# MoE expert weight chunks split between the sync and scalar DMA queues, with a new hand-over after the overflow pass

A Trainium2 kernel in raw Bass, reviewed for correctness before it was run.

## The reference

~~~python
import math
import jax, jax.numpy as jnp
from jax import lax
import numpy as np
D_MODEL = 1024
BATCH = 1
SEQ = 256
DEPTH = 2
HEAD_DIM = 64
ROPE_THETA = 10000.0
EPS = 1e-6
SWA_WIDTH = D_MODEL // 2
SWA_Q_HEADS = SWA_WIDTH // HEAD_DIM
SWA_KV_HEADS = SWA_Q_HEADS // 4
SWA_GROUP = SWA_Q_HEADS // SWA_KV_HEADS
WINDOW = 128
BLOCK = 128
DIFF_V_DIM = 2 * HEAD_DIM
DIFF_WIDTH = D_MODEL - SWA_WIDTH
DIFF_HEADS = DIFF_WIDTH // DIFF_V_DIM
MIX_WIDTH = SWA_WIDTH + DIFF_WIDTH
COL_QA = SWA_Q_HEADS * HEAD_DIM
COL_KA = SWA_KV_HEADS * HEAD_DIM
COL_VA = SWA_KV_HEADS * HEAD_DIM
COL_QD = DIFF_HEADS * 2 * HEAD_DIM
COL_KD = DIFF_HEADS * 2 * HEAD_DIM
COL_VD = DIFF_HEADS * DIFF_V_DIM
IN_COLS = COL_QA + COL_KA + COL_VA + COL_QD + COL_KD + COL_VD
SPLITS = [COL_QA, COL_QA + COL_KA, COL_QA + COL_KA + COL_VA,
          COL_QA + COL_KA + COL_VA + COL_QD,
          COL_QA + COL_KA + COL_VA + COL_QD + COL_KD]
D_FF = 3584
N_EXPERTS = 8
TOP_K = 2
MOE_ROWS = 256
N_DENSE = (DEPTH + 1) // 2
N_MOE = DEPTH // 2
N_MOD = 6
kernel_name = "hybrid_swa_sink_diffattn_moe_adaln_encoder"
def rms_norm(x, g):
    xf = x.astype(jnp.float32)
    y = xf * lax.rsqrt(jnp.mean(xf * xf, axis=-1, keepdims=True) + EPS)
    return (y * g.astype(jnp.float32)).astype(x.dtype)
def rope_tables(positions):
    inv = 1.0 / (ROPE_THETA ** (jnp.arange(0, HEAD_DIM, 2, dtype=jnp.float32) / HEAD_DIM))
    ang = positions.astype(jnp.float32)[..., None] * inv
    return jnp.cos(ang)[:, :, None, :], jnp.sin(ang)[:, :, None, :]
def apply_rope(t, cos, sin):
    t1, t2 = jnp.split(t.astype(jnp.float32), 2, axis=-1)
    return jnp.concatenate([t1 * cos - t2 * sin, t2 * cos + t1 * sin], axis=-1).astype(t.dtype)
def window_attention(q, k, v, sink):
    B, S = q.shape[0], q.shape[1]
    nb = S // BLOCK
    qb = q.reshape(B, nb, BLOCK, SWA_KV_HEADS, SWA_GROUP, HEAD_DIM)
    def band(t):
        tb = t.reshape(B, nb, BLOCK, SWA_KV_HEADS, HEAD_DIM)
        tp = jnp.pad(tb, ((0, 0), (1, 1), (0, 0), (0, 0), (0, 0)))
        return jnp.concatenate([tp[:, :-2], tp[:, 1:-1], tp[:, 2:]], axis=2)
    kb, vb = band(k), band(v)
    q_pos = jnp.arange(S).reshape(nb, BLOCK)
    k_pos = (jnp.arange(nb)[:, None] - 1) * BLOCK + jnp.arange(3 * BLOCK)[None, :]
    kp = k_pos[:, None, :]
    valid = (jnp.abs(q_pos[:, :, None] - kp) <= WINDOW) & (kp >= 0) & (kp < S)
    s = jnp.einsum('bnqhgd,bnkhd->bnhgqk', qb, kb,
                   preferred_element_type=jnp.float32) * (HEAD_DIM ** -0.5)
    s = jnp.where(valid[None, :, None, None], s, -jnp.inf)
    sk = sink.astype(jnp.float32).reshape(1, 1, SWA_KV_HEADS, SWA_GROUP, 1, 1)
    m = jnp.maximum(s.max(axis=-1, keepdims=True), sk)
    p = jnp.exp(s - m)
    p = p / (p.sum(axis=-1, keepdims=True) + jnp.exp(sk - m))
    o = jnp.einsum('bnhgqk,bnkhd->bnqhgd', p.astype(v.dtype), vb)
    return o.reshape(B, S, SWA_WIDTH)
def diff_attention(q, k, v, lam, subln_g, lambda_init):
    B, S = q.shape[0], q.shape[1]
    nb = S // BLOCK
    qb = jnp.moveaxis(q.reshape(B, nb, BLOCK, DIFF_HEADS, 2, HEAD_DIM), 1, 0)
    def one_block(q_blk):
        s = jnp.einsum('bqhcd,bkhcd->bhcqk', q_blk, k,
                       preferred_element_type=jnp.float32) * (HEAD_DIM ** -0.5)
        p = jax.nn.softmax(s, axis=-1)
        a = p[:, :, 0] - lam * p[:, :, 1]
        return jnp.einsum('bhqk,bkhe->bqhe', a.astype(v.dtype), v)
    o = lax.map(one_block, qb)
    o = jnp.moveaxis(o, 0, 1).reshape(B, S, DIFF_HEADS, DIFF_V_DIM)
    o = rms_norm(o, subln_g) * (1.0 - lambda_init)
    return o.reshape(B, S, DIFF_WIDTH)
def token_mixer(h, cos, sin, w_in, w_out, sink, lq1, lk1, lq2, lk2, subln_g, lambda_init):
    B, S = h.shape[0], h.shape[1]
    proj = h @ w_in
    qa, ka, va, qd, kd, vd = jnp.split(proj, SPLITS, axis=-1)
    qa = apply_rope(qa.reshape(B, S, SWA_Q_HEADS, HEAD_DIM), cos, sin)
    ka = apply_rope(ka.reshape(B, S, SWA_KV_HEADS, HEAD_DIM), cos, sin)
    va = va.reshape(B, S, SWA_KV_HEADS, HEAD_DIM)
    qd = apply_rope(qd.reshape(B, S, 2 * DIFF_HEADS, HEAD_DIM), cos, sin).reshape(B, S, DIFF_HEADS, 2, HEAD_DIM)
    kd = apply_rope(kd.reshape(B, S, 2 * DIFF_HEADS, HEAD_DIM), cos, sin).reshape(B, S, DIFF_HEADS, 2, HEAD_DIM)
    vd = vd.reshape(B, S, DIFF_HEADS, DIFF_V_DIM)
    lam = (jnp.exp(jnp.sum(lq1.astype(jnp.float32) * lk1.astype(jnp.float32)))
           - jnp.exp(jnp.sum(lq2.astype(jnp.float32) * lk2.astype(jnp.float32))) + lambda_init)
    ya = window_attention(qa, ka, va, sink)
    yd = diff_attention(qd, kd, vd, lam, subln_g, lambda_init)
    return jnp.concatenate([ya, yd], axis=-1) @ w_out
def swiglu(h, w_gate, w_up, w_down):
    return (jax.nn.silu(h @ w_gate) * (h @ w_up)) @ w_down
def moe_swiglu(h, router_w, w_gate, w_up, w_down):
    B, S, D = h.shape
    xt = h.reshape(-1, D)
    N = xt.shape[0]
    logits = jnp.dot(xt, router_w, preferred_element_type=jnp.float32)
    top_val, top_idx = lax.top_k(logits, TOP_K)
    top_w = jax.nn.softmax(top_val, axis=-1)
    flat_e = top_idx.reshape(-1)
    flat_tok = jnp.repeat(jnp.arange(N, dtype=jnp.int32), TOP_K)
    flat_w = top_w.reshape(-1)
    order = jnp.argsort(flat_e)
    sorted_e = flat_e[order]
    counts = jnp.bincount(flat_e, length=N_EXPERTS)
    starts = jnp.cumsum(counts) - counts
    padded = (counts + MOE_ROWS - 1) // MOE_ROWS * MOE_ROWS
    pad_ends = jnp.cumsum(padded)
    pad_starts = pad_ends - padded
    dest = pad_starts[sorted_e] + jnp.arange(N * TOP_K) - starts[sorted_e]
    P = (N * TOP_K + MOE_ROWS - 1) // MOE_ROWS * MOE_ROWS + N_EXPERTS * MOE_ROWS
    n_chunks = P // MOE_ROWS
    buf_tok = jnp.full((P,), N, jnp.int32).at[dest].set(flat_tok[order])
    buf_w = jnp.zeros((P,), jnp.float32).at[dest].set(flat_w[order])
    chunk_e = jnp.minimum(jnp.searchsorted(pad_ends, jnp.arange(n_chunks) * MOE_ROWS, side='right'),
                          N_EXPERTS - 1)
    xs = xt[jnp.minimum(buf_tok, N - 1)].reshape(n_chunks, MOE_ROWS, D)
    def expert_block(args):
        xc, e = args
        return swiglu(xc, w_gate[e], w_up[e], w_down[e])
    ys = lax.map(expert_block, (xs, chunk_e)).reshape(P, D)
    out = jnp.zeros((N, D), ys.dtype).at[buf_tok].add(ys * buf_w[:, None].astype(ys.dtype), mode='drop')
    return out.reshape(B, S, D)
def setup_inputs(seed: int = 0) -> dict:
    key = jax.random.key(seed)
    ks = jax.random.split(key, 24)
    f32 = jnp.float32
    nrm = lambda k, shape, s: jax.random.normal(k, shape, f32) * s
    D, F, E = D_MODEL, D_FF, N_EXPERTS
    return {
        "x": nrm(ks[0], (BATCH, SEQ, D), 1.0),
        "c": nrm(ks[1], (BATCH, D), 1.0),
        "positions": jnp.broadcast_to(jnp.arange(SEQ, dtype=jnp.int32)[None, :], (BATCH, SEQ)),
        "ada_w": nrm(ks[2], (DEPTH, D, N_MOD * D), D ** -0.5),
        "ada_b": nrm(ks[3], (DEPTH, N_MOD * D), 0.02),
        "norm_mix_g": 1.0 + nrm(ks[4], (DEPTH, D), 0.02),
        "norm_ffn_g": 1.0 + nrm(ks[5], (DEPTH, D), 0.02),
        "w_in": nrm(ks[6], (DEPTH, D, IN_COLS), D ** -0.5),
        "w_out": nrm(ks[7], (DEPTH, MIX_WIDTH, D), MIX_WIDTH ** -0.5),
        "sink": nrm(ks[8], (DEPTH, SWA_Q_HEADS), 0.5),
        "lam_q1": nrm(ks[9], (DEPTH, HEAD_DIM), 0.1),
        "lam_k1": nrm(ks[10], (DEPTH, HEAD_DIM), 0.1),
        "lam_q2": nrm(ks[11], (DEPTH, HEAD_DIM), 0.1),
        "lam_k2": nrm(ks[12], (DEPTH, HEAD_DIM), 0.1),
        "subln_g": 1.0 + nrm(ks[13], (DEPTH, DIFF_V_DIM), 0.02),
        "ffn_w_gate": nrm(ks[14], (N_DENSE, D, F), D ** -0.5),
        "ffn_w_up": nrm(ks[15], (N_DENSE, D, F), D ** -0.5),
        "ffn_w_down": nrm(ks[16], (N_DENSE, F, D), F ** -0.5),
        "router_w": nrm(ks[17], (N_MOE, D, E), D ** -0.5),
        "moe_w_gate": nrm(ks[18], (N_MOE, E, D, F), D ** -0.5),
        "moe_w_up": nrm(ks[19], (N_MOE, E, D, F), D ** -0.5),
        "moe_w_down": nrm(ks[20], (N_MOE, E, F, D), F ** -0.5),
        "final_g": 1.0 + nrm(ks[21], (D,), 0.02),
    }
def reference(x, c, positions, ada_w, ada_b, norm_mix_g, norm_ffn_g, w_in, w_out, sink,
              lam_q1, lam_k1, lam_q2, lam_k2, subln_g, ffn_w_gate, ffn_w_up, ffn_w_down,
              router_w, moe_w_gate, moe_w_up, moe_w_down, final_g):
    cos, sin = rope_tables(positions)
    c_act = jax.nn.silu(c)
    for layer in range(DEPTH):
        mod = c_act @ ada_w[layer] + ada_b[layer]
        sh_m, sc_m, g_m, sh_f, sc_f, g_f = [t[:, None, :] for t in jnp.split(mod, N_MOD, axis=-1)]
        lambda_init = 0.8 - 0.6 * math.exp(-0.3 * layer)
        h = rms_norm(x, norm_mix_g[layer]) * (1.0 + sc_m) + sh_m
        x = x + g_m * token_mixer(h, cos, sin, w_in[layer], w_out[layer], sink[layer],
                                  lam_q1[layer], lam_k1[layer], lam_q2[layer], lam_k2[layer],
                                  subln_g[layer], lambda_init)
        h = rms_norm(x, norm_ffn_g[layer]) * (1.0 + sc_f) + sh_f
        if layer % 2 == 0:
            i = layer // 2
            y = swiglu(h, ffn_w_gate[i], ffn_w_up[i], ffn_w_down[i])
        else:
            i = layer // 2
            y = moe_swiglu(h, router_w[i], moe_w_gate[i], moe_w_up[i], moe_w_down[i])
        x = x + g_f * y
    return rms_norm(x, final_g)
_drawn_inputs = setup_inputs
def setup_inputs(seed=0):
    import zlib
    import numpy as np
    out = dict(_drawn_inputs(seed))
    spreads = {}
    factors = {'norm_mix_g': 2.72,
     'sink': 64.0,
     'lam_q1': 4.274,
     'lam_q2': 2.974,
     'subln_g': 3.343,
     'final_g': 7.581}
    for name, (base, spread) in spreads.items():
        noise = np.random.default_rng([zlib.crc32(name.encode()), seed]).standard_normal(out[name].shape)
        drawn = base * np.exp(spread * noise) if base else spread * noise
        out[name] = __import__('jax').numpy.asarray(drawn.astype(out[name].dtype))
    for name, factor in factors.items():
        out[name] = (out[name] * factor).astype(out[name].dtype)
    return out
~~~

## The kernel before

This version passed the check below.

Parts that the change does not touch are left out, as marked.

~~~python
import collections
import math
from contextlib import ExitStack
import numpy as np
import concourse.bass as bass
from concourse import mybir
ALU = mybir.AluOpType
ACT = mybir.ActivationFunctionType
AX_X = mybir.AxisListType.X
F32 = mybir.dt.float32
F32R = mybir.dt.float32r
I32 = mybir.dt.int32
U32 = mybir.dt.uint32
P = 128
D = 1024
SEQ = 256
DEPTH = 2
NT = SEQ // P
KD = D // P
HEAD = 64
HALF = HEAD // 2
EPS = 1e-6
N_WIN = 8
N_DIFF = 4
WIN_WIDTH = 512
IN_COLS = 2304
D_FF = 3584
BLOCK = 512
NB = D_FF // BLOCK
HB = BLOCK // 2
N_EXP = 8
MAX_OVER = 5
SCALE = HEAD ** -0.5
MASKED = -1e30
ROUNDER = 12582912.0
TWO_PI_PARTS = (6.28125, 0.0019350051879882812, 3.0199159819567e-07)
CH = 4096
PART = CH // 2
PARTS = 6
IN_CHUNKS = 5
OUT_CHUNKS = 2
ADA_CHUNKS = 12
RING = 3
SPARE = (RING, RING + 1)
ADA_FIRST = 4
ADA_LATER = [[(0, n) for n in range(ADA_FIRST, ADA_CHUNKS)], [(1, n) for n in range(8, ADA_CHUNKS)]]
ADA_STEP = [[0, 1, 2, 3, 4, 5, 6, 7], [0, 1, 2, 3]]
ADA_BLOCKS = (1, 2, 3, 4)
ADA_SLOTS = (1, 2)
# ... lines 50 to 55 left out
IN_PARTS, OUT_PARTS = 2 * IN_CHUNKS, 2 * OUT_CHUNKS
IN_BASE = [0, IN_PARTS + OUT_PARTS + NB * PARTS]
OUT_BASE = [b + IN_PARTS for b in IN_BASE]
FF_BASE = [b + OUT_PARTS for b in OUT_BASE]
UNITS = 16
PAIRS = UNITS // 2
IN_ORDER = [(0, 0), (1, 0), (0, 1), (1, 1)] + [(c, t) for c in range(2, IN_CHUNKS) for t in range(NT)]
IN_BANK = [0, 1, 2, 3, 4, 5, 6, 7, 0, 1]
OUT_ORDER = [(0, 0), (1, 0), (0, 1), (1, 1)]
OUT_BANK = {(0, 0): 2, (1, 0): 4, (0, 1): 3, (1, 1): 5}
VECS = 7 * KD
LEAD = [(s, a) for s in range(2) for a in (1, 0)]
LEAD_BANK = [(0, 1), (4, 6)]
LEAD_UNITS = [0, 2, 1, 3]
LOGIT_BANK = (4, 6)
TURNS = 2 * NT
TURN_BANK = [[4, 5, 6, 7], [4, 5, 6, 7], [0, 1, 2, 3]]
NPH = 2
WIDE = (2048, 1536)
COL = (512, 384)
HU = 256
KINDS = ("gate", "up", "down")
CHUNKS = KD
DOWN_RUNS = (((0, 4),), ((0, 3),))
SHORT_RUNS = (((0, 2), (2, 2)), ((0, 2), (2, 1)))
J = [sum(r for _, r in runs) for runs in DOWN_RUNS]
BLOCKS = 4
LANE = CH * 4
LANES = 9
RING_BYTES = LANES * LANE
EARLY = 4
LOADED = 24
SLOT_RANK = (0, 5, 1, 6, 3, 7, 2, 4)
SLOT_PASSES = ("A", "X", "ABX", "X", "AX", "X", "AB", "A")
GROUPS = ((0,), (1,), (2, 3), (4,), (5, 6), (7,))
OVER_PASSES = "AB"
PASS_ROWS = {"A": 64, "B": 64, "X": 32}
SLOT_CAP = [sum(PASS_ROWS[c] for c in passes) for passes in SLOT_PASSES]
SLOT_BASE = [sum(SLOT_CAP[:s]) for s in range(N_EXP)]
OVER_BASE = sum(SLOT_CAP)
OVER_CAP = 128
LAST = N_EXP - 1
GROUP_OF = [j for j, group in enumerate(GROUPS) for s in group]
GROUP_CAP = [sum(SLOT_CAP[s] for s in group) for group in GROUPS]
GROUP_BASE = [SLOT_BASE[group[0]] for group in GROUPS]
MOST = max(GROUP_CAP)
GROUP_AT = [0, max(GROUP_CAP[0::2])]
ROWS_WIDE = GROUP_AT[1] + max(GROUP_CAP[1::2])
UNIT_BANKS = {"A": (0, 1), "B": (2, 3), "X": (4,)}
DOWN_AT = ({"A": (5, 0)}, {"X": (7, 0)}, {"A": (5, 0), "B": (6, 0), "X": (7, 0)}, {"X": (7, HU)},
           {"A": (5, 0), "X": (7, 0)}, {"X": (7, 0)}, {"A": (5, 0), "B": (6, 0)}, {"A": (5, 0)})
SHARES_BANK = (3,)
DOWN_FREE = (0, 0, 2, 0, 4, 5, 5, 7)
OVER_DOWN_AT = {"A": (5, 0), "B": (6, 0)}
GATHER_BANKS = ((2,), (0, 1, 2, 3), (0, 1), (2, 3, 6), (4,))
FIRST_GATHER = (2, 3, 6, 7)
OVER_GATHER = (2, 3)
STEPS = [(s, n) for group in GROUPS for n in range(NPH) for s in group]
# ... lines 114 to 130 left out
LAST_DOWN = tuple(range(0, CHUNKS, 2)) + tuple(range(1, CHUNKS, 2))
def chunk_order():
    order = []
    for s, n in STEPS:
        for part, kind in enumerate(("gate", "up")):
            order += [(kind, s, n, i) for i in range(CHUNKS)]
            for t, m in step_before(s, n):
                half = down_count(t, m) // 2
                order += [("down", t, m, i) for i in range(half * part, half * part + half)]
        if (s, n) == STEPS[-1]:
            order += [("down", s, n, i) for i in LAST_DOWN]
    return order
def chunk_bytes(kind, s, n, i):
    runs = runs_of(s, n)
    return 4 * (runs[i % len(runs)][1] * D if kind == "down" else WIDE[n])
Place = collections.namedtuple("Place", "g at free lanes")
def plan_chunks():
    top, lanes, held, plan = 0, 0, [], {}
    for g, chunk in enumerate(chunk_order()):
        size = chunk_bytes(*chunk)
        at = top if top + size <= RING_BYTES else 0
        top = at + size
        prior = [h for h, first, last in held if first < top and at < last]
        held = [h for h in held if not prior or h[0] > max(prior)] + [(g, at, top)]
        fresh = range(lanes, max(lanes, -(-top // LANE)))
        lanes = max(lanes, -(-top // LANE))
        assert len(held) <= LOADED and (not prior or max(prior) >= g - LOADED)
        plan[chunk] = Place(g, at // 4, max(prior) if prior else None, fresh)
    return plan
CHUNK_PLAN = plan_chunks()
N_CHUNKS = len(CHUNK_PLAN)
UNITS_BEFORE = [sum(len(units_of(SLOT_PASSES[s])) for s, _ in STEPS[:p]) for p in range(len(STEPS))]
def bank_copied(s, n, bank):
    p = STEPS.index((s, n))
    for q in range(p - 1, -1, -1):
        banks = [UNIT_BANKS[c][b] for c, b in turn_order(SLOT_PASSES[STEPS[q][0]])]
        if bank in banks:
            return UNITS_BEFORE[q] + banks.index(bank) + 1
    return 0
OVER_ORDER = ([(kind, 0, i) for kind in ("gate", "up") for i in range(CHUNKS)]
              + [("gate", 1, i) for i in range(CHUNKS)] + [("down", 0, i) for i in range(0, 4)]
              + [("up", 1, i) for i in range(CHUNKS)] + [("down", 0, i) for i in range(4, CHUNKS)]
              + [("down", 1, i) for i in range(CHUNKS)])
OVER_CHUNKS = len(OVER_ORDER)
OVER_RING = 8
ADD_AT = {(1, 1): 0, (3, 0): 1, (4, 0): 2, (5, 0): 3, (6, 0): 4, (LAST, 1): 5}
ADD_SLOTS = ((0,), (1,), (2,), (3,), (4,), (5, 6), (LAST,))
ADD_BANKS = ((5, 6, 5, 6), (0, 1, 2, 3), (2, 3, 5, 6), (0, 1, 2, 3), (4, 5, 6, 4), (2, 3, 6, 7))
ADD_QUARTERS = ((0, 2), (1, 3))
TOGETHER = len(ADD_BANKS) - 1
OVER_AT = (1, 1)
OVER_CHUNK = ("down", *step_before(*OVER_AT)[0], 0)
ROW_IDS = [(s, c) for s in range(N_EXP) for c in SLOT_PASSES[s]]
LAST_BANK = (2, 3, 6, 7)
ROPE_GROUPS = [[(0, 8, 0)], [(0, 2, 4), (256, 4, 6)], [(0, 8, 8)], [(0, 4, 12)], []]
V_GROUPS = [[], [(128, 128, 0)], [], [(256, 256, 128)], [(0, 256, 384)]]
QK_TILES = 14
# ... lines 188 to 191 left out
class MainSlot:
# ... lines 193 to 203 left out
    def turned_half(self, c, n):
        return int(c == "B" or (self.s, n) == (LAST, NPH - 1))
    def runs(self, n):
        return runs_of(self.s, n)
    def buffer(self, *chunk):
        return CHUNK_PLAN[(chunk[0], self.s, *chunk[1:])].g % LOADED
    def at_word(self, *chunk):
        return CHUNK_PLAN[(chunk[0], self.s, *chunk[1:])].at
    def loaded(self, *chunk):
        return 16 * (CHUNK_PLAN[(chunk[0], self.s, *chunk[1:])].g // LOADED + 1)
    def used(self, *chunk):
        return CHUNK_PLAN[(chunk[0], self.s, *chunk[1:])].g + 1
class OverSlot:
# ... lines 217 to 229 left out
    def turned_half(self, c, n):
        return int(c == "B")
    def runs(self, n):
        return SHORT_RUNS[n]
    def buffer(self, *chunk):
        return OVER_ORDER.index(chunk) % OVER_RING
    def at_word(self, *chunk):
        return self.buffer(*chunk) * (CH // 2)
    def loaded(self, *chunk):
        p = OVER_ORDER.index(chunk)
        per = len(range(p % OVER_RING, OVER_CHUNKS, OVER_RING))
        return self.s * (16 * per) + 16 * (p // OVER_RING + 1)
    def used(self, *chunk):
        return self.s * OVER_CHUNKS + (OVER_ORDER.index(chunk) + 1)
def tiles_of(n):
# ... lines 245 to 285 left out
def build(nc, x_in, c_in, positions, inv_freq, ada_w, ada_b, mix_g, ffn_g, w_in, w_out, sink,
# ... lines 287 to 289 left out
    with ExitStack() as ctx:
# ... lines 291 to 302 left out
        W = [place(f"weights{i}", [P, CH], F32, lane(j)) for i, j in enumerate((0, 1, 4))]
# ... lines 304 to 334 left out
        E = place("E", [P, 2, 4, SEQ], F32, at + 5120)
        tmp = place("tmp", [P, 2, 512], F32, at + 9216)
        tmp_row = place("tmp_row", [P, 2, 512], F32, at + 13312)
        PT = place("PT", [P, 2, 4, P], F32, at + 13312)
# ... lines 339 to 387 left out
        A = place("A", [P, DEPTH, 2, KD], F32)
# ... lines 389 to 407 left out
        oh = place("oh", [P, NT, 2, N_EXP], F32)
        dlt = place("dlt", [P, NT], F32)
        edl = place("edl", [P, NT], F32)
        den2 = place("den2", [P, NT], F32)
        w12 = place("w12", [P, 2, NT], F32)
        chosen = place("chosen", [P, NT, N_EXP], F32)
        wtmp = place("wtmp", [P, NT, N_EXP], F32)
        posS = place("posS", [P, NT, N_EXP], F32)
        dest_f = place("dest_f", [P, NT, 2], F32)
        table = place("table", [P, 2, N_EXP + MAX_OVER], I32)
        over_mark = place("over_mark", [P, 1], F32)
        over_end = place("over_end", [P, 1], F32)
        ssq_half = place("ssq_half", [P, NT, 2], F32)
        pickT["X"] = place("pickTX", [P, NT, P], F32, at_mask)
        pick2 = place("pick2", [P, NT, P], F32, at_mask + 1024)
        row_diag = place("row_diag", [P, 2, NT, P], F32, at_mask)
        rows_of = place("rows_of", [P, 2, NT, P], F32, at_gate + D * 4)
        shares_of = place("shares_of", [P, 2, NT, P], F32, at_gate + D * 4 + 2048)
        row_id = place("row_id", [P, len(ROW_IDS)], F32)
        over_id = place("over_id", [P, 2], F32)
        pid = place("pid", [P, 1], F32)
        in_pass = {w: place(f"in_pass{w}", [P, 1], F32) for w in (64, 32)}
        small = [at_gate]
        def over_gate(name, shape):
            size = int(np.prod(shape[1:])) * 4
# ... lines 433 to 460 left out
        ps = ctx.enter_context(nc.psum_tensor("ps", [P, 8, 512], F32))
        def sem(name):
            return ctx.enter_context(nc.semaphore(name))
# ... lines 464 to 491 left out
            sem("gap_ready"), sem("gap_exp"), sem("chosen_ready"), sem("pos_ps"))
        dve_step, out_ready, out_written = sem("dve_step"), sem("out_ready"), sem("out_written")
        m_loaded = [sem(f"m_loaded{i}") for i in range(LOADED)]
        y_last, half_sq, x_in_bank = sem("y_last"), sem("half_sq"), sem("x_in_bank")
        def signals(name, loaded):
            return Signals(loaded, *(sem(name + what) for what in Signals._fields[1:]))
        over_less, over_picked = sem("over_less"), sem("over_picked")
        main = signals("m_", m_loaded)
        over = signals("o_", [sem(f"o_loaded{i}") for i in range(OVER_RING)])
        spread_ready, spread_ps, spread_done = sem("spread_ready"), sem("spread_ps"), sem("spread_done")
        pick_ready, summed, added, last_ps = sem("pick_ready"), sem("summed"), sem("added"), sem("last_ps")
        over_pick, over_summed, over_added = sem("over_pick"), sem("over_summed"), sem("over_added")
        over_marked = sem("over_marked")
        def bias_loads(layer, rounds):
            src = ada_b[layer].rearrange("(r g n) -> g r n", r=3, g=4)
            return [(modrow[32 * g:32 * g + 32, rounds, :], src[g][rounds].partition_broadcast(32))
                    for g in range(4)]
        row_loads = [
            (vecrows[0:KD, :], c_in[0].rearrange("(k p) -> k p", p=P)),
            (vecrows[KD:3 * KD, :], mix_g.rearrange("l (k p) -> (l k) p", p=P)),
            (vecrows[3 * KD:5 * KD, :], ffn_g.rearrange("l (k p) -> (l k) p", p=P)),
            (vecrows[5 * KD:VECS, :], ada_b[0, 0:2 * D].rearrange("(k p) -> k p", p=P)),
        ]
        step_loads = [
            (pos_i[:], positions[0].rearrange("(t p) -> p t", p=P)),
            (inv[:], inv_freq[0].partition_broadcast(P)),
        ]
        const_loads = [
# ... lines 520 to 523 left out
        CONSTS = 16 * len(const_loads)
        SETUP = 10
# ... lines 526 to 565 left out
        hd_ff = [t[:].rearrange("p (k n) -> p k n", n=D) for t in (Hd, Ld)]
        def held(slot):
            return W[slot][:] if slot < RING else spare[slot][:]
        def halves(hslot):
            return (Hg[hslot][:], Lg[hslot][:]) if hslot < 2 else (Hd[:], Ld[:])
        def straight_parts(kind, layer, c):
# ... lines 572 to 575 left out
            for h in range(2):
                if hslot == 2:
                    freed = 0
                elif i >= 2:
                    freed = base + h - 3
                elif layer:
                    freed = FF_BASE[0] + PARTS * (NB - 1) + 2 * i + h + 1
                else:
                    freed = 0
                yield base + h, plan[(kind, layer, c)][0], hslot, h * n, n, freed
        block = ctx.enter_context(nc.Block())
        def lead_block(n):
            s, a = LEAD[n]
            return (ps[:, LEAD_BANK[s][0], a * P:a * P + P], modrow[:, 0, (2 * a + s) * P:(2 * a + s) * P + P],
                    ps[:, LEAD_BANK[s][1], a * P:a * P + P])
        COLUMN_ROUNDS = [(), ((0, 1, 6), (0, 2, 7)), ((1, 0, 7),), ((1, 1, 6), (1, 2, 7))]
        NEW_KINDS = [[], [(0, (2, 6))], [(1, (0, 2))], [(1, (2, 6))]]
        @block.sync
        def _(sp):
            def free(holder):
                if holder is None:
                    return
                what, value = holder
                if what == "ada":
                    sp.wait_ge(ada_used, value)
                elif what == "parts":
                    sp.wait_ge(parts_used, value)
                else:
                    sp.wait_ge(hi_done, value)
                    sp.wait_ge(lo_done, value)
            def load(name, dst, src):
                slot, holder, _ = plan[name]
                free(holder)
                sp.dma_start(dst, src).then_inc(w_loaded[slot], 16)
            def ada(chunks):
                for layer, n in chunks:
                    slot = plan[("ada", layer, n)][0]
                    load(("ada", layer, n), held(slot).rearrange("p (k n) -> p k n", k=2),
                         ada_v[layer, n // 4, n % 4])
            def lead_columns_in(c, h):
# ... lines 616 to 643 left out
            def dense():
# ... lines 645 to 649 left out
                for j in range(NB):
                    for c in range(2):
# ... lines 652 to 659 left out
                        else:
                            slot_split(c, j)
                        dst = W[c][:, :].rearrange("p (k g n) -> p k g n", k=4, g=2)
                        for g, view in enumerate((gate_v, up_v)):
                            sp.dma_start(dst[:, :, g, :], view[0, j, :, 4 * c:4 * c + 4, :]).then_inc(w_loaded[c], 16)
                    before = [n for n, slot in ada_of_block(j - 1) if slot == 2]
                    if before:
                        sp.wait_ge(ada_summed, before[0] + 1)
                    else:
                        slot_split(2, j)
                    sp.dma_start(W[2][:, :].rearrange("p (k n) -> p k n", n=D),
                                 down_v[0, j, :, :, :]).then_inc(w_loaded[2], 16)
            def load_chunk(z, sig, e, kind, n, i):
                b, at = z.buffer(kind, n, i), z.at_word(kind, n, i)
                if kind != "down":
                    view = moe_gate_v if kind == "gate" else moe_up_v
                    src = view[bass.ds(e, 1), :, i:i + 1, 2048 * n:2048 * n + WIDE[n]]
                    sp.dma_start(ring[:, at:at + WIDE[n]].rearrange("p (k n) -> p k n", k=1),
                                 src.rearrange("a p k n -> p (a k) n")).then_inc(sig.loaded[b], 16)
                else:
                    runs = z.runs(n)
                    j, r = runs[i % len(runs)]
                    first = 2048 * n + COL[n] * (i // len(runs)) + P * j
                    src = moe_down_v[bass.ds(e, 1), first:first + P * r, :].rearrange("a (p r) n -> p (a r) n", r=r)
                    sp.dma_start(ring[:, at:at + D * r].rearrange("p (r n) -> p r n", n=D),
                                 src).then_inc(sig.loaded[b], 16)
            def first_free(i):
                if i < 4:
                    sp.wait_ge(ada_used, ada_count(1, 8 + i))
                elif i == 4:
                    sp.wait_ge(hi_done, OUT_BASE[1] + 4)
                    sp.wait_ge(lo_done, OUT_BASE[1] + 4)
                elif i < 7:
                    sp.wait_ge(parts_used, OUT_BASE[1] + 2)
                else:
                    sp.wait_ge(parts_used, OUT_BASE[1] + 4)
            def overflow():
                any_over = sp.value_load(table[0:1, 1, 0:1], min_val=0, max_val=1)
                with sp.If(any_over > 0):
                    with sp.Fori(0, MAX_OVER) as o:
                        used = sp.value_load(table[0:1, 1, bass.ds(o, 1)], min_val=0, max_val=1)
                        with sp.If(used > 0):
                            e = sp.value_load(table[0:1, 0, bass.ds(o + N_EXP, 1)], min_val=0, max_val=N_EXP - 1)
                            z = OverSlot(o)
                            for p, (kind, n, i) in enumerate(OVER_ORDER):
                                if p < OVER_RING:
                                    sp.wait_ge(main.used, CHUNK_PLAN[OVER_CHUNK].g)
                                else:
                                    sp.wait_ge(over.used, z.used(*OVER_ORDER[p - OVER_RING]))
                                load_chunk(z, over, e, kind, n, i)
                            sp.wait_ge(over.used, z.used(*OVER_ORDER[-1]))
                            sp.dma_start(over_mark[0:1, :], inv_freq[0:1, 0:1]).then_inc(over_marked, 16)
            def early_chunks():
                for kind, s, n, i in chunk_order()[:EARLY]:
                    for fresh in CHUNK_PLAN[(kind, s, n, i)].lanes:
                        first_free(fresh)
                    load_chunk(MainSlot(s), main, N_EXP - 1, kind, n, i)
            def experts():
                expert = {0: N_EXP - 1}
                for kind, s, n, i in chunk_order()[EARLY:]:
                    if (kind, s, n, i) == OVER_CHUNK:
                        overflow()
                    if s not in expert:
                        sp.wait_ge(table_ready, 1)
                        r = SLOT_RANK[s]
                        expert[s] = sp.value_load(table[0:1, 0, r:r + 1], min_val=0, max_val=N_EXP - 1)
                    chunk = CHUNK_PLAN[(kind, s, n, i)]
                    for fresh in chunk.lanes:
                        first_free(fresh)
                    if chunk.free is not None:
                        sp.wait_ge(main.used, chunk.free + 1)
                    load_chunk(MainSlot(s), main, expert[s], kind, n, i)
            for dst, src in row_loads:
                sp.dma_start(dst, src).then_inc(rows_loaded, 16)
            lead_ada(0)
            lead_ada(1)
            lead_columns_in(0, 0)
            lead_columns_in(0, 1)
            lead_ada(2)
            lead_columns_in(1, 0)
            lead_ada(3)
            lead_columns_in(1, 1)
            mixer(0)
            sp.wait_ge(ada_used, ADA_CHUNKS)
# ... lines 744 to 804 left out
        def _(act):
            for t in range(NT):
                act.dma_start(x[:, t, :], x_in[0, t * P:t * P + P, :]).then_inc(x_loaded, 16)
            for dst, src in step_loads:
                act.dma_start(dst, src, allow_slow_non_contiguous=True).then_inc(steps_loaded, 16)
            act.wait_ge(rows_loaded, 16 * len(row_loads))
            act.activation(vecrows[0:KD, :], vecrows[0:KD, :], ACT.Silu).then_inc(vec_silu, 1)
            def high(q, wslot, hslot, off, n, loaded, freed):
                act.wait_ge(w_loaded[wslot], loaded)
                if not isinstance(freed, int) or freed > 0:
                    act.wait_ge(parts_used, freed)
                act.activation(halves(hslot)[0][:, off:off + n], W[wslot][:, off:off + n],
                               ACT.Copy).then_inc(hi_done, 1)
# ... lines 818 to 820 left out
            def square(n, i):
                done, first, step = ((x_loaded, 16 * NT, 0), (x_mixed, 2, 2), (x_ffn, 2, 2))[n]
                t = tiles_of(n)[i]
                act.wait_ge(done, first + i * step)
                act.activation(xn[:, t, :], x[:, t, :], ACT.Square, accum_out=ssq[:, t:t + 1]).then_inc(sq_done, 1)
            def ffn_square(i):
# ... lines 827 to 902 left out
            def dense():
# ... lines 904 to 911 left out
                def turned(b, i):
                    act.wait_ge(at_ps, b * nu + (i + 1))
                    act.activation(aTh[:, i % 2, :, :], turn_bank(i).rearrange("p (k n) -> p k n", k=2),
                                   ACT.Copy).then_inc(at_hi, 1)
                def first():
                    part(0, 4)
                    silu(0, 0)
# ... lines 919 to 957 left out
            def silu(sig, z, n):
                units = units_of(z.passes)
                for i, (c, b) in enumerate(units):
                    if i < len(units) - 1:
                        act.wait_ge(sig.part, z.part("gate", n, i))
                    else:
                        act.wait_ge(sig.used, z.used("gate", n, CHUNKS - 1))
                    act.activation(unit_act(c, b, n), unit_bank(c, b, n), ACT.Silu).then_inc(sig.silu, 1)
            def turned_units(sig, z, n):
                for i, (c, b) in enumerate(turn_order(z.passes)):
                    act.wait_ge(sig.turned, z.at(n, i))
                    act.activation(unit_turned(z, c, b, n), unit_bank(c, b, n).rearrange("p (j n) -> p j n", n=P),
                                   ACT.Copy).then_inc(sig.copied, 1)
            def modulated_rows(sig, count, at, n, banks):
                act.wait_ge(sig.gathered, count)
                for k in range(KD):
                    a = act.activation(hX[:, k, at:at + n], gathered_at(n, banks, k), ACT.Identity,
                                       bias=modc[:, 1, 3, k:k + 1], scale=A[:, 1, 1, k:k + 1])
                a.then_inc(sig.rows, 1)
            def modulated_group(j, banks):
                modulated_rows(main, j, GROUP_AT[j % 2], GROUP_CAP[j], banks)
            def step(s, n):
                z = MainSlot(s)
                if (s, n) == OVER_AT:
                    silu(main, z, n)
                    act.wait_ge(table_ready, 1)
                    overflow()
                if n == NPH - 1 and s == GROUPS[GROUP_OF[s]][-1]:
                    if s < LAST:
                        modulated_group(GROUP_OF[s] + 1, GATHER_BANKS[GROUP_OF[s]])
                if (s, n) != OVER_AT:
                    silu(main, z, n)
                if (s, n) == (LAST, NPH - 1):
                    act.wait_ge(added, 2 * TOGETHER + 2)
                    for i in range(2 * NT):
                        t, h = tiles_of(2 * DEPTH)[i // 2], i % 2
                        act.activation(ps[:, LAST_BANK[i], :], x[:, t, 512 * h:512 * h + 512],
                                       ACT.Copy).then_inc(x_in_bank, 1)
                turned_units(main, z, n)
            def overflow():
                any_over = act.value_load(table[0:1, 1, 0:1], min_val=0, max_val=1)
                with act.If(any_over > 0):
                    with act.Fori(0, MAX_OVER) as o:
                        used = act.value_load(table[0:1, 1, bass.ds(o, 1)], min_val=0, max_val=1)
                        with act.If(used > 0):
                            z = OverSlot(o)
                            modulated_rows(over, o + 1, z.rows_at, OVER_CAP, OVER_GATHER)
                            for n in range(NPH):
                                silu(over, z, n)
                                turned_units(over, z, n)
            def experts():
                act.wait_ge(gate_ff, 8 * 16 * DEPTH)
# ... lines 1010 to 1090 left out
        def _(dve):
# ... lines 1092 to 1105 left out
            def steps():
                dve.wait_ge(steps_loaded, 16 * len(step_loads))
                then(dve.tensor_copy(pos_f[:], pos_i[:]))
                for t in range(NT):
# ... lines 1110 to 1359 left out
            def dense():
# ... lines 1361 to 1370 left out
                def products(b, at):
                    for n, slot in ada_of_block(b)[at:at + 1]:
                        dve.wait_ge(w_loaded[slot], plan[("ada", 1, n)][2])
                        if n == 4:
                            dve.wait_ge(ada_rows, 1)
# ... lines 1376 to 1386 left out
                        dve.wait_ge(ada_summed, n + 1)
                def first():
                    gated(0, 0)
                    part(0, 4)
# ... lines 1391 to 1458 left out
            def gated(sig, z, n):
                units = units_of(z.passes)
                for i, (c, b) in enumerate(units):
                    if i < len(units) - 1:
                        dve.wait_ge(sig.part, z.part("up", n, i))
                    else:
                        dve.wait_ge(sig.used, z.used("up", n, CHUNKS - 1))
                    dve.tensor_tensor(unit_act(c, b, n), unit_act(c, b, n), unit_bank(c, b, n),
                                      ALU.mult).then_inc(sig.act, 1)
            def output_rows(sig, z):
                a = sum(c != "X" for c in z.passes)
                dve.wait_ge(sig.used, z.used("down", NPH - 1, BLOCKS * len(z.runs(NPH - 1)) - 1))
                if "X" in z.passes:
                    bank, col = z.down_at["X"]
# ... lines 1473 to 1478 left out
            def output_main(s):
                output_rows(main, MainSlot(s)).then_inc(main.y, 1)
            def token_rows():
                for to, of in ((row_diag, lambda r, t: dest_f[:, t, r:r + 1]), (w_diag, lambda r, t: w12[:, r, t:t + 1])):
# ... lines 1483 to 1528 left out
            def step_of(s, n):
# ... lines 1530 to 1541 left out
                if (s, n) == OVER_AT:
                    dve.wait_ge(table_ready, 1)
                    overflow()
                    picks_of(j + 1)
# ... lines 1546 to 1569 left out
            def overflow():
                any_over = dve.value_load(table[0:1, 1, 0:1], min_val=0, max_val=1)
                with dve.If(any_over > 0):
                    with dve.Fori(0, MAX_OVER) as o:
                        used = dve.value_load(table[0:1, 1, bass.ds(o, 1)], min_val=0, max_val=1)
                        with dve.If(used > 0):
                            z = OverSlot(o)
                            dve.wait_ge(main.gathered, GROUP_OF[OVER_AT[0]])
                            def half_picked(i):
                                i.then_inc(over_picked, 1)
                                dve.wait_ge(over_picked, o + 1)
                            picks(over_rel, OVER_CAP, half_picked).then_inc(over.pick, 1)
                            dve.wait_ge(over.pick, o + 1)
                            dve.tensor_scalar(over_rel[:], over_rel[:], -float(OVER_CAP), None, ALU.add).then_inc(over_less, 1)
                            dve.wait_ge(over_less, o * 2 + 1)
                            for n in range(NPH):
                                gated(over, z, n)
                            output_rows(over, z).then_inc(over.y, 1)
                            over_shares(o)
                            dve.wait_ge(over_marked, o * 16 + 16)
                            dve.memset(over_end[:], 0.0)
            def gates_of_rows():
# ... lines 1592 to 1599 left out
            def experts():
                rows_of_tokens()
                expert_table()
                for s, n in STEPS:
                    step_of(s, n)
                dve.wait_ge(main.used, MainSlot(LAST).used("down", NPH - 1, CHUNKS - 1))
                dve.tensor_tensor(ysb[:, 0, :], ps[:, 5, :], gate2[:], ALU.mult).then_inc(y_last, 1)
            def last_slot():
# ... lines 1608 to 1716 left out
            def expert_table():
# ... lines 1718 to 1730 left out
                then(dve.reduce_sum(tabf[:, 0, N_EXP:N_EXP + MAX_OVER], sel[:], AX_X))
                dve.tensor_copy(table[:], tabf[:]).then_inc(table_ready, 1)
            columns()
            dve.wait_ge(x_loaded, 16 * NT)
# ... lines 1735 to 1840 left out
        def _(pe):
            def ada_chunk(layer, n, bank=2):
                slot, _, loaded = plan[("ada", layer, n)]
                r, q = n // 4, n % 4
                pe.wait_ge(w_loaded[slot], loaded)
                if q == 0 and layer + r:
                    pe.wait_ge(mod_ready, 3 * layer + r)
# ... lines 1848 to 1860 left out
            def lead_chunk(n):
                s, a = LEAD[n]
                slot, _, loaded = plan[("ada", 0, n)]
                pe.wait_ge(w_loaded[slot], loaded)
                if s and a:
                    pe.wait_ge(tr_copied, 2)
# ... lines 1867 to 2027 left out
            def turn(i, b):
# ... lines 2029 to 2034 left out
                mm.then_inc(at_ps, 1)
            def down(i, ns, b, is_first, is_last=False):
                half, t = i % 2, i // 2
                if 0 in ns:
# ... lines 2039 to 2052 left out
            def dense():
                low_k, high_k = range(0, KD // 2), range(KD // 2, KD)
                def sum_rows(r):
# ... lines 2056 to 2061 left out
                    mm.then_inc(ada_rows, 1)
                def first():
                    gate_up(0, range(KD), 0, True)
                    pe.wait_ge(x_mixed, 4)
# ... lines 2066 to 2168 left out
            def unit_sums(sig, z, kind, n, between=lambda i: None):
                units = units_of(z.passes)
                for i in range(CHUNKS):
                    buffer, word = z.buffer(kind, n, i), z.at_word(kind, n, i)
                    pe.wait_ge(sig.loaded[buffer], z.loaded(kind, n, i))
                    if sig is main and (z.s, n) == (0, 0) and kind == "gate":
                        pe.wait_ge(first_rows, i // 2 + 1)
                    for u, (c, b) in enumerate(units):
# ... lines 2177 to 2179 left out
                        elif i == 0:
                            prior = z.bank_copied(n, bank)
                            if not isinstance(prior, int) or prior > 0:
                                pe.wait_ge(sig.copied, prior)
                        rows = PASS_ROWS[c]
                        groups, tile = P // rows, tile_rows(z.passes, c)
# ... lines 2186 to 2192 left out
                        if i == CHUNKS - 1 and u < len(units) - 1:
                            mm.then_inc(sig.part, 1)
                    mm.then_inc(sig.used, 1)
                    if i % 2:
                        between(i // 2)
# ... lines 2198 to 2207 left out
            def down_sums(sig, z, n, chunks=None):
# ... lines 2209 to 2212 left out
                if 0 in chunks:
                    pe.wait_ge(sig.copied, z.at(n, len(units_of(z.passes)) - 1))
                    if n == 0 and z.down_free:
                        pe.wait_ge(main.y, z.down_free)
                    if n == NPH - 1 and not z.starts:
                        pe.wait_ge(main.y, z.s)
                for i in chunks:
                    buffer, word = z.buffer("down", n, i), z.at_word("down", n, i)
                    pe.wait_ge(sig.loaded[buffer], z.loaded("down", n, i))
                    block, (first, r) = i // len(runs), runs[i % len(runs)]
                    for c in z.passes:
# ... lines 2224 to 2226 left out
                        for j in range(r):
# ... lines 2228 to 2234 left out
                            for q in range(P // tile):
                                g, at_row = q // per, tile * (q % per)
                                mm = pe.matmul(ps[tile * q:tile * q + tile, bank, col:col + w],
# ... lines 2238 to 2241 left out
                                               skip_group_check=True)
                    mm.then_inc(sig.used, 1)
            def rows_to_tokens(z, c, t, q, bank, start, stop):
                if c == "X":
# ... lines 2246 to 2275 left out
            def step(s, n):
# ... lines 2277 to 2302 left out
                if (s, n) == OVER_AT:
                    pe.wait_ge(table_ready, 1)
                    overflow()
                if (s, n) == (LAST, NPH - 1):
# ... lines 2307 to 2319 left out
            def overflow():
                any_over = pe.value_load(table[0:1, 1, 0:1], min_val=0, max_val=1)
                with pe.If(any_over > 0):
                    with pe.Fori(0, MAX_OVER) as o:
                        used = pe.value_load(table[0:1, 1, bass.ds(o, 1)], min_val=0, max_val=1)
                        with pe.If(used > 0):
# ... lines 2326 to 2328 left out
                            gather(over, o + 1, OVER_CAP, OVER_GATHER)
                            pe.wait_ge(over.rows, o + 1)
                            unit_sums(over, z, "gate", 0)
                            unit_sums(over, z, "up", 0)
# ... lines 2333 to 2338 left out
                            down_sums(over, z, 1)
                            pe.wait_ge(over.y, o + 1)
                            pe.wait_ge(over_pick, o * 4 + 4)
                            for c in OVER_PASSES:
# ... lines 2343 to 2434 left out
_INS = ["x", "c", "positions", "inv_freq", "ada_w", "ada_b", "norm_mix_g", "norm_ffn_g", "w_in", "w_out",
        "sink", "lam_q1", "lam_k1", "lam_q2", "lam_k2", "subln_g", "ffn_w_gate", "ffn_w_up", "ffn_w_down",
        "router_w", "moe_w_gate", "moe_w_up", "moe_w_down", "final_g"]
def kernel(**inputs):
# ... lines 2439 to 2444 left out
    for name in _INS:
        a = np.ascontiguousarray(data[name])
        arrays[f"in_{name}_dram"] = a
        args.append(nc.dram_tensor(f"in_{name}_dram", a.shape, mybir.dt.from_np(a.dtype), kind="ExternalInput").ap())
    out = nc.dram_tensor("out_0_dram", (1, SEQ, D), F32, kind="ExternalOutput").ap()
# ... lines 2450 to 2453 left out
~~~

## The change

From chunk 32 on, every second expert weight chunk is issued from the scalar engine's DMA queue, so the sync engine no longer issues the whole stream. The scalar engine issues its share at two points of each step, just before it would wait for the gate sums and for the turned units anyway. Each planned chunk now carries the running maximum of everything that must be consumed before it, so either queue can wait on its own. Chunks shortly after the overflow point stay on the sync queue, and later scalar loads wait for a marker that sync sends once overflow is over.

~~~diff
--- before.py
+++ after.py
@@ -84,8 +84,9 @@
 LANES = 9
 RING_BYTES = LANES * LANE
 EARLY = 4
 LOADED = 24
+SHARED = 32
 SLOT_RANK = (0, 5, 1, 6, 3, 7, 2, 4)
 SLOT_PASSES = ("A", "X", "ABX", "X", "AX", "X", "AB", "A")
 GROUPS = ((0,), (1,), (2, 3), (4,), (5, 6), (7,))
 OVER_PASSES = "AB"
@@ -144,9 +145,9 @@
     runs = runs_of(s, n)
     return 4 * (runs[i % len(runs)][1] * D if kind == "down" else WIDE[n])
 Place = collections.namedtuple("Place", "g at free lanes")
 def plan_chunks():
-    top, lanes, held, plan = 0, 0, [], {}
+    top, lanes, freed, held, plan = 0, 0, -1, [], {}
     for g, chunk in enumerate(chunk_order()):
         size = chunk_bytes(*chunk)
         at = top if top + size <= RING_BYTES else 0
         top = at + size
@@ -154,10 +155,14 @@
         held = [h for h in held if not prior or h[0] > max(prior)] + [(g, at, top)]
         fresh = range(lanes, max(lanes, -(-top // LANE)))
         lanes = max(lanes, -(-top // LANE))
         assert len(held) <= LOADED and (not prior or max(prior) >= g - LOADED)
-        plan[chunk] = Place(g, at // 4, max(prior) if prior else None, fresh)
+        freed = max([freed] + prior)
+        plan[chunk] = Place(g, at // 4, freed if freed >= 0 else None, fresh)
     return plan
+def by_scalar(g):
+    past = g - CHUNK_PLAN[OVER_CHUNK].g
+    return g >= SHARED and g % 2 == 1 and not 0 < past <= LOADED
 CHUNK_PLAN = plan_chunks()
 N_CHUNKS = len(CHUNK_PLAN)
 UNITS_BEFORE = [sum(len(units_of(SLOT_PASSES[s])) for s, _ in STEPS[:p]) for p in range(len(STEPS))]
 def bank_copied(s, n, bank):
@@ -416,8 +421,9 @@
         dest_f = place("dest_f", [P, NT, 2], F32)
         table = place("table", [P, 2, N_EXP + MAX_OVER], I32)
         over_mark = place("over_mark", [P, 1], F32)
         over_end = place("over_end", [P, 1], F32)
+        over_pass = place("over_pass", [P, 1], F32)
         ssq_half = place("ssq_half", [P, NT, 2], F32)
         pickT["X"] = place("pickTX", [P, NT, P], F32, at_mask)
         pick2 = place("pick2", [P, NT, P], F32, at_mask + 1024)
         row_diag = place("row_diag", [P, 2, NT, P], F32, at_mask)
@@ -500,9 +506,9 @@
         over = signals("o_", [sem(f"o_loaded{i}") for i in range(OVER_RING)])
         spread_ready, spread_ps, spread_done = sem("spread_ready"), sem("spread_ps"), sem("spread_done")
         pick_ready, summed, added, last_ps = sem("pick_ready"), sem("summed"), sem("added"), sem("last_ps")
         over_pick, over_summed, over_added = sem("over_pick"), sem("over_summed"), sem("over_added")
-        over_marked = sem("over_marked")
+        over_marked, over_passed = sem("over_marked"), sem("over_passed")
         def bias_loads(layer, rounds):
             src = ada_b[layer].rearrange("(r g n) -> g r n", r=3, g=4)
             return [(modrow[32 * g:32 * g + 32, rounds, :], src[g][rounds].partition_broadcast(32))
                     for g in range(4)]
@@ -589,8 +595,22 @@
             return (ps[:, LEAD_BANK[s][0], a * P:a * P + P], modrow[:, 0, (2 * a + s) * P:(2 * a + s) * P + P],
                     ps[:, LEAD_BANK[s][1], a * P:a * P + P])
         COLUMN_ROUNDS = [(), ((0, 1, 6), (0, 2, 7)), ((1, 0, 7),), ((1, 1, 6), (1, 2, 7))]
         NEW_KINDS = [[], [(0, (2, 6))], [(1, (0, 2))], [(1, (2, 6))]]
+        def load_chunk(queue, z, sig, e, kind, n, i):
+            b, at = z.buffer(kind, n, i), z.at_word(kind, n, i)
+            if kind != "down":
+                view = moe_gate_v if kind == "gate" else moe_up_v
+                src = view[bass.ds(e, 1), :, i:i + 1, 2048 * n:2048 * n + WIDE[n]]
+                queue.dma_start(ring[:, at:at + WIDE[n]].rearrange("p (k n) -> p k n", k=1),
+                             src.rearrange("a p k n -> p (a k) n")).then_inc(sig.loaded[b], 16)
+            else:
+                runs = z.runs(n)
+                j, r = runs[i % len(runs)]
+                first = 2048 * n + COL[n] * (i // len(runs)) + P * j
+                src = moe_down_v[bass.ds(e, 1), first:first + P * r, :].rearrange("a (p r) n -> p (a r) n", r=r)
+                queue.dma_start(ring[:, at:at + D * r].rearrange("p (r n) -> p r n", n=D),
+                             src).then_inc(sig.loaded[b], 16)
         @block.sync
         def _(sp):
             def free(holder):
                 if holder is None:
@@ -668,22 +688,8 @@
                     else:
                         slot_split(2, j)
                     sp.dma_start(W[2][:, :].rearrange("p (k n) -> p k n", n=D),
                                  down_v[0, j, :, :, :]).then_inc(w_loaded[2], 16)
-            def load_chunk(z, sig, e, kind, n, i):
-                b, at = z.buffer(kind, n, i), z.at_word(kind, n, i)
-                if kind != "down":
-                    view = moe_gate_v if kind == "gate" else moe_up_v
-                    src = view[bass.ds(e, 1), :, i:i + 1, 2048 * n:2048 * n + WIDE[n]]
-                    sp.dma_start(ring[:, at:at + WIDE[n]].rearrange("p (k n) -> p k n", k=1),
-                                 src.rearrange("a p k n -> p (a k) n")).then_inc(sig.loaded[b], 16)
-                else:
-                    runs = z.runs(n)
-                    j, r = runs[i % len(runs)]
-                    first = 2048 * n + COL[n] * (i // len(runs)) + P * j
-                    src = moe_down_v[bass.ds(e, 1), first:first + P * r, :].rearrange("a (p r) n -> p (a r) n", r=r)
-                    sp.dma_start(ring[:, at:at + D * r].rearrange("p (r n) -> p r n", n=D),
-                                 src).then_inc(sig.loaded[b], 16)
             def first_free(i):
                 if i < 4:
                     sp.wait_ge(ada_used, ada_count(1, 8 + i))
                 elif i == 4:
@@ -705,21 +711,24 @@
                                 if p < OVER_RING:
                                     sp.wait_ge(main.used, CHUNK_PLAN[OVER_CHUNK].g)
                                 else:
                                     sp.wait_ge(over.used, z.used(*OVER_ORDER[p - OVER_RING]))
-                                load_chunk(z, over, e, kind, n, i)
+                                load_chunk(sp, z, over, e, kind, n, i)
                             sp.wait_ge(over.used, z.used(*OVER_ORDER[-1]))
                             sp.dma_start(over_mark[0:1, :], inv_freq[0:1, 0:1]).then_inc(over_marked, 16)
             def early_chunks():
                 for kind, s, n, i in chunk_order()[:EARLY]:
                     for fresh in CHUNK_PLAN[(kind, s, n, i)].lanes:
                         first_free(fresh)
-                    load_chunk(MainSlot(s), main, N_EXP - 1, kind, n, i)
+                    load_chunk(sp, MainSlot(s), main, N_EXP - 1, kind, n, i)
             def experts():
                 expert = {0: N_EXP - 1}
                 for kind, s, n, i in chunk_order()[EARLY:]:
                     if (kind, s, n, i) == OVER_CHUNK:
                         overflow()
+                        sp.dma_start(over_pass[0:1, :], inv_freq[0:1, 0:1]).then_inc(over_passed, 16)
+                    if by_scalar(CHUNK_PLAN[(kind, s, n, i)].g):
+                        continue
                     if s not in expert:
                         sp.wait_ge(table_ready, 1)
                         r = SLOT_RANK[s]
                         expert[s] = sp.value_load(table[0:1, 0, r:r + 1], min_val=0, max_val=N_EXP - 1)
@@ -727,9 +736,9 @@
                     for fresh in chunk.lanes:
                         first_free(fresh)
                     if chunk.free is not None:
                         sp.wait_ge(main.used, chunk.free + 1)
-                    load_chunk(MainSlot(s), main, expert[s], kind, n, i)
+                    load_chunk(sp, MainSlot(s), main, expert[s], kind, n, i)
             for dst, src in row_loads:
                 sp.dma_start(dst, src).then_inc(rows_loaded, 16)
             lead_ada(0)
             lead_ada(1)
@@ -975,10 +984,24 @@
                                        bias=modc[:, 1, 3, k:k + 1], scale=A[:, 1, 1, k:k + 1])
                 a.then_inc(sig.rows, 1)
             def modulated_group(j, banks):
                 modulated_rows(main, j, GROUP_AT[j % 2], GROUP_CAP[j], banks)
+            left, expert = [c for c in CHUNK_PLAN if by_scalar(CHUNK_PLAN[c].g)], {0: N_EXP - 1}
+            def loads_ahead_of(chunk):
+                while left and CHUNK_PLAN[left[0]].free < CHUNK_PLAN[chunk].g:
+                    kind, s, n, i = left.pop(0)
+                    g, _, free, _ = CHUNK_PLAN[(kind, s, n, i)]
+                    if s not in expert:
+                        act.wait_ge(table_ready, 1)
+                        r = SLOT_RANK[s]
+                        expert[s] = act.value_load(table[0:1, 0, r:r + 1], min_val=0, max_val=N_EXP - 1)
+                    if g > CHUNK_PLAN[OVER_CHUNK].g:
+                        act.wait_ge(over_passed, 16)
+                    act.wait_ge(main.used, free + 1)
+                    load_chunk(act, MainSlot(s), main, expert[s], kind, n, i)
             def step(s, n):
                 z = MainSlot(s)
+                loads_ahead_of(("gate", s, n, CHUNKS - 1))
                 if (s, n) == OVER_AT:
                     silu(main, z, n)
                     act.wait_ge(table_ready, 1)
                     overflow()
@@ -992,8 +1015,9 @@
                     for i in range(2 * NT):
                         t, h = tiles_of(2 * DEPTH)[i // 2], i % 2
                         act.activation(ps[:, LAST_BANK[i], :], x[:, t, 512 * h:512 * h + 512],
                                        ACT.Copy).then_inc(x_in_bank, 1)
+                loads_ahead_of(("up", s, n, CHUNKS - 1))
                 turned_units(main, z, n)
             def overflow():
                 any_over = act.value_load(table[0:1, 1, 0:1], min_val=0, max_val=1)
                 with act.If(any_over > 0):
~~~

## The check

The check is the build for the chip, then a run in the instruction-level simulator with its race detector on. The run must end, and the outputs must be finite and agree with the reference within bounds. The ways it can end:

A. it passes
B. a data race: two accesses to the same memory (SBUF, PSUM or DRAM) that nothing orders, a PSUM bank conflict among them
C. a semaphore race: a wait that different increments can meet, or an increment or clear that is not ordered with a wait and can change what the wait sees
D. deadlock or hang: instructions wait on each other for ever, whether the build finds the cycle, the simulator stops, or the run times out
E. NaN or inf turns up in an output or on the way
F. wrong values: finite, but they differ from the reference by more than the check allows
G. a read of memory that was never written or still holds another tile's data, or an access out of bounds
H. the build refuses the kernel: no space, an operand or instruction that the hardware rules do not allow, or a check of the builder such as low-precision accumulation
I. the chip stops the program with an error

## The review, before the run

The numbers below assume that `step_before`, whose body is left out, returns the preceding step.

**Ring memory written from two queues.** Formerly a chunk with no `prior` relied on earlier waits by the same engine. Now `freed = max([freed] + prior)` makes each wait cover all earlier ones. Any older overlapping chunk is either in `prior` or was dropped from `held` at an index no greater than `freed`. PE increments `main.used` in chunk order, so `main.used >= free + 1` orders PE's reads before the new write on either queue.

Worked placements:
- Chunk 33 lies at bytes 112640 to 118784, over chunks 13 and 14, so free is 14.
- Chunk 35 wraps to 0, over 18 to 20, so free is 20.
- Chunk 37 has free 23, chunk 63 has 45, and chunk 89 has 74.

No scalar chunk has `free` None.

**First use of lanes.** The ninth lane is claimed at chunk 16, so every `first_free` wait stays on sync. A scalar chunk inherits that order through sync, DMA, PE and `main.used`.

**`m_loaded[g % 24]`.** Sync and scalar DMAs now share odd semaphores. `len(held) <= LOADED` gives free >= g-24. Chunk g is therefore issued only after PE waited for g-24 and used it. Two increments for one semaphore are never in flight together, including at the hand-overs 9 to 33, 41 to 65 and 65 to 89.

**Overflow.** The chunk counts are 16, 20, 20, then eight gates, so OVER_CHUNK is 64. It is even, which matters because `not 0 < past <= LOADED` does not exclude the chunk itself. All gate, up and half-down counts are even, so its parity holds.
- Sync waits for `main.used` 64 before it reuses the ring. By then every scalar chunk below 64 has been consumed.
- Odd chunks 65 to 87 stay on sync.
- Chunk 89 waits for `over_passed`, sent after sync's last `over.used` wait. The marker is sent outside the `If`, so it arrives exactly once whether or not overflow runs.

**Scalar deadlock, the place that deserves the least trust.** `loads_ahead_of` blocks an in-order engine that PE also needs.
- Gate call: it loads chunks with free < G7, so it waits for at most gate chunk 6. PE gets there using rows and bank copies that ACT produced in earlier steps. Every chunk up to G7 has free < G7, so `silu` cannot starve.
- Up call: it comes after `silu`, which the up sums need. It waits for at most up chunk 6, while `turned_units` needs chunk 7 anyway.
- Between the calls PE may need chunks up to U7. From G7 to U7 is at most about 96 KB of a 144 KB ring, so those chunks were already issued.
- OVER_AT: the gate call reaches nothing past 63. Chunk 89 has free 74, which is not below U7 = 73, so it goes out in step (2,0), after ACT's own overflow.
- Last step: ACT waits for `added` between the calls. Even the remaining (7,0) downs end only 114688 bytes after G7, so they were loaded at the gate call. After U7 only 80 KB follows, so the last up call empties `left`.

**`table_ready` on ACT.** The first wait comes with chunk 37, in the up call of (0,1). DVE runs `expert_table()` before any `step_of`, and ACT has already passed the turned units of (0,0). There is no cycle.

**Registers.** `expert[1]` is loaded before the overflow loop and used after it, as on sync. ACT already used `value_load`, `If` and `Fori`.

**Queue rules.** These are plain copies without cast or transpose. The Trainium skill's DMA page allows them from ACT exactly as from SP.

**Storage.** `over_pass` is four bytes per partition and is never read. It is written by one DMA whose completion ACT awaits. One more semaphore is used. SBUF and semaphore headroom are not visible, but the additions are tiny.

**Scope.** `load_chunk` moves out of the sync body and needs the `moe_*_v` views at build scope. Their definitions are not shown, though `hd_ff` and similar views sit at that level.

**Numerics.** The same bytes reach the same words with the same expert index, so results are unchanged.

Chances: A 86, B 3, C 3, D 4, E 0.5, F 1, G 0.5, H 1.5, I 0.5.

Forecast: A.

## The result

The version passed the check. It also gave the right result on a Trainium2 chip.

## Why

The sizes and indices below assume that slots 0 and 1 use the one-run rows of `DOWN_RUNS` and that `step_before` returns the preceding step. The bodies of `runs_of` and `step_before` are left out.

**Ring bytes on two queues.** The load-bearing edit in the plan is `freed = max([freed] + prior)`.
- Chunk 24 holds bytes 36864 to 53248. Chunk 38 (32768 to 40960) overlaps it, so chunk 24 leaves `held` there.
- Chunk 39 (40960 to 49152) lies wholly in chunk 24's old bytes, yet finds no `prior`. The old plan gave it `None`. That was safe only because sync had already waited for chunk 24 to be used before it issued chunk 38.
- Chunk 39 is now scalar's. The running maximum gives it free 24, so `act.wait_ge(main.used, free + 1)` waits for 25.
- With the old `None`, the comparison in `loads_ahead_of` would have failed in Python. Had `None` merely been skipped, ACT's DMA could have overwritten bytes PE was still reading (not run).

**The load semaphores.** The entries left in `held` are consecutive, so `len(held) <= LOADED` means free is at least g-24. A chunk is therefore issued only after PE has waited for and used the previous chunk on the same `m_loaded` semaphore. That holds across queues too, for example from chunk 9 (sync) to 33 (scalar), and from 65 (sync) to 89 (scalar). The Trainium skill's DMA page says why it matters: two transfers in flight on one semaphore can satisfy a wait early.

**The overflow hand-over.** The window `not 0 < past <= LOADED` keeps chunks 65 to 87 on sync.
- Suppose the window were dropped. Chunk 65 (114688 to 131072) has free 48, and the up call of step (1,0) reaches every chunk with free below 53. ACT would stop there on `over_passed`, ahead of `turned_units` for (1,0) and ahead of its own `overflow()`.
- In sync's order, `overflow()` comes before the `over_passed` marker. If an overflow slot is used, sync first waits for `main.used` 64. PE must finish the (1,1) gates for that, and by `bank_copied` they need the copies ACT has not made. The three would hang (not run). Without overflow, sync sends the marker and ACT goes on.
- With the window, the first scalar chunk after the hand-over is 89, free 74. It goes out in step (2,0), after ACT's overflow.
- For these chunks the `over_passed` wait is a second lock. Each has free of at least 65, so `main.used` already implies that chunk 64 was consumed, and sync issues chunk 64 after its overflow. The marker stands outside the `If`, so it arrives once either way.

**ACT blocking ahead of its own work.** On `main.used`, the gate call waits at most for gate chunk 6. The up call comes after `silu` and waits at most for up chunk 6. `turned_units` then needs the last sums anyway. If the up call's load had been placed before `silu`, PE's progress through the up sums could have depended on work queued behind the wait (not run).

**Not settled.** PE's `step` is partly left out, so the claim that PE reaches gate chunk 6 without new ACT work rests on the passing run. Whether the drawn data used an overflow slot is not shown. No run with a part removed is shown.

## On a chip

A simulator pass leaves open how DMAs issued from SP and ACT interleave in time on real hardware; the DMA page says both feed the same 16 engines and that completion is not first in, first out. This version was also right on a Trainium2 chip, but nothing shown says whether that run entered the overflow branch or whether the split saved any time.

## The review in hindsight

The forecast was right. The step that decided it was the pair of bounds on ACT's blocking ("it waits for at most gate chunk 6", "it comes after `silu`, which the up sums need") together with "Chunk 89 has free 74, which is not below U7 = 73", which puts the first post-overflow scalar load after ACT's own overflow.

The review justified the running maximum in general terms. It did not name chunk 39, where `prior` is empty and the edit is needed.

Its Overflow paragraph names `over_passed` as what chunk 89 waits for, which is true, but does not name `main.used` there. Given the 24-chunk window, `main.used` already orders that load after sync's overflow. The window is the part that prevents a hang, and the review did not work out what would happen without it. Neither point changes the verdict.

## What to carry to other kernels

When one in-order stream of loads is split over two queues, look for every load that had no wait of its own because an earlier load on the same queue had waited; each whose earlier load is now on the other queue needs its own bound, such as a running maximum. Check that a completion semaphore shared by both queues never has two transfers in flight where a wait is meant for one of them alone. When a compute engine takes over loads, bound what each new wait can require, and check that nothing required lies behind that wait in the engine's own program, optional branches included.
